# A change to a kernel

A Trainium2 kernel in Tile for eight cores. Each change is traced through the code before it is run; then its result is given, and at the end why.

## The inputs

From the reference program:

~~~python
D_MODEL = 1024
BATCH = 1
SEQ = 256
DEPTH = 2
N_MIXERS = 2
N_POOL_LAYERS = (DEPTH + 1) // 2
N_DN_LAYERS = DEPTH // 2
RMS_EPS = 1e-6
POOL_WINDOWS = (2, 4, 8, 16)
POOL_GROUPS = len(POOL_WINDOWS)
POOL_GROUP_DIM = D_MODEL // POOL_GROUPS
DN_HEAD_DIM = 128
DN_HEADS = D_MODEL // DN_HEAD_DIM
DN_KEY_DIM = DN_HEADS * DN_HEAD_DIM
DN_CONV = 4
DN_CHUNK = 64
DN_IN_DIM = 4 * DN_KEY_DIM + 2 * DN_HEADS
DENSE_FF = 2816
N_EXPERTS = 8
TOP_K = 2
EXPERT_FF = 3584
kernel_name = "hybrid_pool_gdn_moe_trunk"
_drawn_inputs = setup_float32
def setup_float32(seed: int = 0) -> dict:
    key = jax.random.key(0)
    ks = jax.random.split(key, 24)
    f32 = jnp.float32
    D = D_MODEL
    NP, ND = N_POOL_LAYERS, N_DN_LAYERS
    def nrm(k, shape, fan_in):
        return jax.random.normal(k, shape, f32) * (fan_in ** -0.5)
    def gain(k, shape):
        return 1.0 + 0.05 * jax.random.normal(k, shape, f32)
    dt = jnp.exp(jax.random.uniform(ks[10], (ND, DN_HEADS), f32,
                                    minval=math.log(1e-3), maxval=math.log(1e-1)))
    return {
        "x": jax.random.normal(ks[0], (BATCH, SEQ, D), f32),
        "norm_mix_g": gain(ks[1], (DEPTH, D)),
        "norm_ffn_g": gain(ks[2], (DEPTH, D)),
        "pool_w_in": nrm(ks[3], (NP, D, D), D),
        "pool_w_group": nrm(ks[4], (NP, POOL_GROUPS, POOL_GROUP_DIM, POOL_GROUP_DIM), POOL_GROUP_DIM),
        "pool_scale": gain(ks[5], (NP, D)),
        "dn_w_in": nrm(ks[6], (ND, D, DN_IN_DIM), D),
        "dn_conv_w": nrm(ks[7], (ND, DN_CONV, 3 * DN_KEY_DIM), DN_CONV),
        "dn_a_log": jnp.log(jax.random.uniform(ks[8], (ND, DN_HEADS), f32, minval=1.0, maxval=16.0)),
        "dn_dt_bias": dt + jnp.log(-jnp.expm1(-dt)),
        "dn_norm_g": gain(ks[9], (ND, DN_HEAD_DIM)),
        "dn_w_out": nrm(ks[11], (ND, DN_KEY_DIM, D), DN_KEY_DIM),
        "ffn_w_gate": nrm(ks[12], (NP, D, DENSE_FF), D),
        "ffn_w_up": nrm(ks[13], (NP, D, DENSE_FF), D),
        "ffn_w_down": nrm(ks[14], (NP, DENSE_FF, D), DENSE_FF),
        "moe_router_w": nrm(ks[15], (ND, D, N_EXPERTS), D),
        "moe_router_b": 0.01 * jax.random.normal(ks[16], (ND, N_EXPERTS), f32),
        "moe_w_gate": nrm(ks[17], (ND, N_EXPERTS, D, EXPERT_FF), D),
        "moe_w_up": nrm(ks[18], (ND, N_EXPERTS, D, EXPERT_FF), D),
        "moe_w_down": nrm(ks[19], (ND, N_EXPERTS, EXPERT_FF, D), EXPERT_FF),
        "final_norm_g": gain(ks[20], (D,)),
    }
def setup_float32(seed=0):
    import zlib
    import numpy as np
    out = dict(_drawn_inputs(seed))
    spreads = {}
    factors = {'moe_router_b': 2.815}
    for name, (base, spread) in spreads.items():
        noise = np.random.default_rng([zlib.crc32(name.encode()), seed]).standard_normal(out[name].shape)
        drawn = base * np.exp(spread * noise) if base else spread * noise
        out[name] = __import__('jax').numpy.asarray(drawn.astype(out[name].dtype))
    for name, factor in factors.items():
        out[name] = (out[name] * factor).astype(out[name].dtype)
    return out
def setup_inputs():
    return {k: jnp.asarray(v).astype(jnp.bfloat16) for k, v in setup_float32(0).items()}
~~~

## The kernel

This version passes the check below. Parts that the changes do not touch are left out, as marked.

~~~python
# ... lines 1 to 6 stand in the diff
BF = mybir.dt.bfloat16
I32 = mybir.dt.int32
OP = mybir.AluOpType
AF = mybir.ActivationFunctionType
GROUPS = [list(range(8))]
EPS = 1e-6
CAP = 96
def input_shard_spec():
# ... lines 15 to 28 left out
def _tables():
# ... lines 30 to 32 left out
    for c in range(8):
        w = (2, 4, 8, 16)[c // 2]
        for o in range(256):
            lo = max(0, o - w + 1)
            band[c, lo : o + 1, o] += 1.0 / min(o + 1, w)
# ... lines 38 to 40 left out
        mlow[c, :c] = 1
    return band.astype(bf), mlow
def kernel(tc, ins, outs):
    nc = tc.nc
    band_np, mlow_np = _tables()
    band_d = nc.inline_tensor(band_np, name="k_band")
    mlow_d = nc.inline_tensor(mlow_np, name="k_mlow")
    pid = nc.partition_id()
# ... lines 49 to 56 stand in the diff
            self.eng, self.held, self.last = eng, False, None
        def hold(self, on):
            self.held, self.last = on, None
        def __getattr__(self, name):
            f = getattr(self.eng, name)
            def call(*a, **kw):
                d = f(*a, **kw)
                if self.held:
                    if self.last is not None:
# ... lines 66 to 69 left out
    V, S, T, G = (Pinned(e) for e in (nc.vector, nc.scalar, nc.tensor, nc.gpsimd))
# ... lines 71 to 77 left out
    def act(*a, **kw):
        d = S.activation(*a, **kw)
        if tabled[0] is not None:
            link(d, tabled[0], mybir.DependencyClass.NoSync, "table")
        since.append(d)
        return d
    def table(name):
        p = S.preload_act_table_set(name)
        for d in since:
            link(p, d, mybir.DependencyClass.NoSync, "table")
        if tabled[0] is not None:
# ... lines 89 to 92 left out
    def wload(out_, in_, dep=None):
        d = nc.sync.dma_start(out=out_, in_=in_)
        if dep is not None:
            link(d, dep, mybir.DependencyClass.Sync, "pace")
        if last_w[0] is not None:
# ... lines 98 to 100 left out
    ident = persist.tile([128, 128], BF, name="ident")
# ... lines 102 to 104 left out
    hT = [persist.tile([128, 8, 256], BF, name="hT%d" % i, tag="hT", bufs=2) for i in range(2)]
    hown = persist.tile([128, 256], F32, name="hown")
    ones_1 = persist.tile([128, 128], BF, name="ones_1")
    ones8 = persist.tile([8, 128], F32, name="ones8")
    epsc = persist.tile([128, 1], F32, name="epsc")
# ... lines 110 to 115 left out
    def keep(t_, base, mult, pattern, fill, op=OP.is_ge):
        G.affine_select(out=t_, in_=t_, compare_op=op, fill=fill, base=base, pattern=pattern, channel_multiplier=mult)
    def upper(t_, strict, fill):
        keep(t_, -strict, -1, [[1, 128]], fill)
    def lower(t_, strict, fill):
        keep(t_, -strict, 1, [[-1, 128]], fill)
    def blocks(t_, n, fill):
        keep(t_, 0, 1, [[-n, 128 // n], [0, n]], fill)
        keep(t_, n - 1, -1, [[n, 128 // n], [0, n]], fill)
    G.memset(ident[:], 1.0)
    upper(ident[:], 0, 0.0)
    lower(ident[:], 0, 0.0)
    G.memset(epsc[:], EPS)
    G.memset(ones8[:], 1.0)
    early = tc.alloc_tile_pool(name="early", bufs=1, side="left")
    dn = tc.alloc_tile_pool(name="dn", bufs=1, side="right")
    rb = dn.tile([128, 256], F32, name="rb")
    lrow = dn.tile([128, 256], F32, name="lrow")
    lcol = dn.tile([128, 2], F32, name="lcol")
    sqo = dn.tile([128, 256], BF, name="sqo")
    table("natural_log_exp_and_others")
    def warm(n, dep, w=128):
        p_ = ptile([128, 128])
        for _ in range(2 * n):
            d = T.matmul(p_[:, 0:w], ones_1[:], ones_1[:, 0:w], start=True, stop=True)
            if dep is not None:
# ... lines 142 to 144 left out
    V.memset(ones_1[:], 1.0)
# ... lines 146 to 156 left out
    ng = dn.tile([128, 1], BF, name="ng")
    fgate = early.tile([128, 8, 352], BF, name="fgate")
    fup = early.tile([128, 8, 352], BF, name="fup")
    dwin = dn.tile([128, 8, 528], BF, name="dwin")
# ... lines 161 to 178 left out
    def gu_chunks(i, step=2):
        return [
            (t_[:, kk : kk + step], d_[:, kk : kk + step, 896 * i : 896 * i + 896])
            for kk in range(0, 8, step)
            for t_, d_ in ((gate_w[i], wg_d), (up_w[i], wu_d))
        ]
    def pump(n, dep):
        for _ in range(min(n, len(pending))):
            o_, i_ = pending.pop(0)
            wload(o_, i_, dep)
            dep = None
    for i in range(3):
        pending += gu_chunks(i)
    def mask(name, value, pool=dn):
        t_ = pool.tile([128, 128], BF, name=name)
        G.memset(t_[:], value)
        return t_
    NEG = -1e30
    uincl = mask("uincl", 1.0)
# ... lines 198 to 206 stand in the diff
    for t_, n in zip(bds, (16, 32, 64)):
        blocks(t_[:], n, 0.0)
    offs = [dn.tile([128, 128], BF, name="off%d" % n) for n in (16, 32, 64)]
    for i in range(3):
        G.tensor_tensor(offs[i][:], bds[i + 1][:], bds[i][:], OP.subtract)
    ustrict = mask("ustrict", 1.0, persist)
    upper(ustrict[:], 1, 0.0)
    iota = persist.tile([128, 128], BF, name="iota")
# ... lines 215 to 217 left out
    for t_ in sels:
        G.memset(t_[:], 0.0)
# ... lines 220 to 229 left out
    for e_ in (V, S, T):
        e_.hold(True)
    pg_ = ptile([128, 32], BF)
    px = [ptile([128, n, 256], BF) for n in (3, 3, 2)]
    def flip(tt):
        for k in range(8):
            T.transpose(px[k // 3][:, k % 3, tt * 128 : tt * 128 + 128], xs[:, tt, k * 128 : k * 128 + 128], ident[:])
    flip(0)
    T.transpose(pg_[:], grow[:], ident[0:32, 0:32])
    V.tensor_copy(gains[:], pg_[:])
    flip(1)
    for tt in range(2):
        act(junk[:], xs[:, tt, :], AF.Square, accum_out=ss0[:, tt : tt + 1])
    for k in range(8):
        if k > 5:
            act(xgT[:, k, :], px[k // 3][:, k % 3, :], AF.Copy, scale=mix_g0[:, k : k + 1])
        else:
            V.tensor_scalar(xgT[:, k, :], px[k // 3][:, k % 3, :], mix_g0[:, k : k + 1], None, OP.mult)
    act(r0[:], ss0[:], AF.Ln, scale=1.0 / 1024, bias=epsc[:])
    act(r0[:], r0[:], AF.Exp, scale=-0.5)
    pu = [ptile([128, 256]) for _ in range(2)]
    for tt in range(2):
# ... lines 252 to 254 left out
    for i, row in enumerate((16, 8, 24)):
# ... lines 256 to 259 left out
    ps = ptile([128, 256], BF)
    for tt in range(2):
        T.transpose(ps[:, tt * 128 : tt * 128 + 128], xo[:, tt, :], ident[:])
    V.tensor_scalar(u[:, 0, :], pu[0][:], r0[:, 0:1], None, OP.mult)
    act(u[:, 1, :], pu[1][:], AF.Copy, scale=r0[:, 1:2])
    act(xoT[:], ps[:], AF.Copy)
    xog = early.tile([128, 256], F32, name="xog")
    act(xog[:], ps[:], AF.Copy, scale=gown[:, 0:1])
    pm = [ptile([128, 256]) for _ in range(2)]
    for tt in range(2):
# ... lines 270 to 272 left out
    act(mT[:, 1, :], pm[1][:], AF.Copy)
# ... lines 274 to 276 left out
    def send0(t_):
        V.scalar_tensor_tensor(t_[:], pp[:], scg[:], xog[:], OP.mult, OP.add)
        V.scalar_tensor_tensor(hown[:], pp[:], scf[:], xoT[:], OP.mult, OP.add)
    def gained(i):
        t_ = persist.tile([128, 256], F32, name="hgain%d" % i, tag="hgain")
        G.tensor_scalar(t_[:], hown[:], gown[:, i : i + 1], None, OP.mult)
        return t_
    def resend(ps, i, hg):
        def f(t_):
            V.scalar_tensor_tensor(t_[:], ps[:], gown[:, i : i + 1], hg[:], OP.mult, OP.add)
            V.tensor_tensor(hown[:], ps[:], hown[:], OP.add)
        return f
    for e_ in (V, S, T):
        e_.hold(False)
    warm(5, mm)
    def share(i, dst, send, nwarm=0):
        rows.append(persist.tile([8, 256], F32, name="rows%d" % i, tag="rows", bufs=2))
# ... lines 294 to 297 left out
        p_ = ptile([1, 256])
        mm = T.matmul(p_[:], ones_1[:, 0:1], sqo[:], start=True, stop=True)
        if nwarm:
            warm(nwarm, mm)
        mark = act(rown[:], p_[:], AF.Copy)
        with tc.collective(replica_groups=GROUPS, shared_outs=[dst, rows[i][:]], sems=2) as cc:
            a = cc.remote_dma_broadcast_einops(dst, hsend[:], remote_sem=cc.sems[0], repeat="R p f -> S p R f")
            b = cc.remote_dma_broadcast_einops(rows[i][:], rown[:], remote_sem=cc.sems[1], repeat="R p f -> S (R p) f")
# ... lines 306 to 318 stand in the diff
        act(rc[:], lc[:], AF.Exp, scale=-0.5)
    zer = early.tile([128, 128], BF, name="zer")
    G.memset(zer[:], 0.0)
    mark = share(0, hT[0][:], send0, 10)
    pd = [ptile([128, 2, 256]) for _ in range(4)]
    for j in range(4):
        T.matmul(pd[j][:].rearrange("p a b -> p (a b)"), zer[:], pw[:, 0:2, :].rearrange("p a b -> p (a b)"), start=True, stop=False)
    win = ins["dn_w_in"][0]
    wload(fdown[:, 0:2, :], fd[0:256].rearrange("(p j) c -> p j c", j=2), mark)
    wload(dwin[:, :, 512:528], win[:, 4096:4112].rearrange("(k p) c -> p k c", p=128))
    wload(alog[:], ins["dn_a_log"].broadcast_to([128, 1]))
    wload(dtb[:], ins["dn_dt_bias"].broadcast_to([128, 1]))
    wload(crow[:], ins["dn_conv_w"][0].rearrange("j (s h c) -> (j s) h c", s=3, c=128)[:, bass.ds(pid, 1), :].rearrange("a o c -> a (o c)"))
    for s in (1, 2, 0, 3):
        wload(
            dwin[:, :, s * 128 : s * 128 + 128],
            win[:, s * 1024 : s * 1024 + 1024].rearrange("(k p) c -> p k c", p=128)[:, :, bass.ds(pid * 128, 128)],
        )
    pump(3, None)
    fact = early.tile([128, 3, 256], BF, name="fact")
    part = early.tile([128, 8, 256], BF, name="part")
    parts_in = early.tile([128, 8, 256], BF, name="parts_in")
    for e_ in (V, S, T):
        e_.hold(True)
    def ffn_in(m):
        n = min(128, 352 - 128 * m)
        ps = ptile([128, 2, 256])
        for i, w in enumerate((fgate, fup)):
            for k in range(8):
                T.matmul(ps[0:n, i, :], w[:, k, m:256:2] if m < 2 else w[:, k, 256:352], hT[0][:, k, :], start=k == 0, stop=k == 7)
        gu = early.tile([128, 2, 256], BF, name="gu", bufs=2)
        V.tensor_tensor(gu[0:n, 0], ps[0:n, 0], rb[0:n], OP.mult)
        V.tensor_tensor(gu[0:n, 1], ps[0:n, 1], rb[0:n], OP.mult)
        sg = early.tile([128, 256], BF, name="sg", bufs=2)
        act(sg[0:n], gu[0:n, 0, :], AF.Silu)
        return V.tensor_tensor(fact[0:n, m, :], sg[0:n], gu[0:n, 1, :], OP.mult)
    def ffn_out(m):
        n = min(128, 352 - 128 * m)
        for j in range(8):
            mm = T.matmul(pd[j // 2][:, j % 2, :], fdown[0:n, m, j * 128 : j * 128 + 128], fact[0:n, m, :], start=False, stop=m == 2 and j % 2 == 1)
            if m == 2 and j % 2:
                if j % 4 == 1:
                    V.tensor_copy(part[:, j - 1 : j + 1, :], pd[j // 2][:])
                else:
                    mark = act(part[:, j - 1 : j + 1, :], pd[j // 2][:], AF.Copy)
        return mm
    rms_row(0)
    table("silu_and_others")
    ffn_in(0)
    ffn_in(1)
    ffn_out(0)
    ffn_in(2)
    ffn_out(1)
    table("natural_log_exp_and_others")
    mm = ffn_out(2)
    for e_ in (V, S, T):
        e_.hold(False)
    with tc.collective(replica_groups=GROUPS, shared_outs=[parts_in[:]], sems=1) as cc:
        inc = cc.remote_dma_broadcast_einops(parts_in[:], part[:], remote_sem=cc.sems[0], rearrange="R p S f -> S p R f")
# ... lines 378 to 380 left out
    wload(ng[:], ins["dn_norm_g"].rearrange("o c -> c o"), mark)
# ... lines 382 to 386 left out
    ps = ptile([128, 256])
    for r in range(8):
        mm = T.matmul(ps[:], ident[:], parts_in[:, r, :], start=r == 0, stop=r == 7)
    warm(9, mm)
    send1 = resend(ps, 1, hg)
    mark = share(1, hT[1][:], send1, 11)
    early.release()
    latel = tc.alloc_tile_pool(name="latel", bufs=1, side="left", reuse_waits="tile")
# ... lines 395 to 397 left out
    def down_chunks(q, cuts=(0, 7, 14, 21, 28)):
        return [
            (down_w[q // 2][:, q % 2, a:b, :], wd_d[:, a:b, 256 * q : 256 * q + 256])
            for a, b in zip(cuts, cuts[1:])
# ... lines 402 to 407 left out
    idle(V.tensor_copy(dwab[:, :, 0], dwin[:, :, bass.ds(pid + 520, 1)].rearrange("p a o -> p (a o)")))
    idle(V.tensor_scalar(dwab[:, :, 1], dwin[:, :, bass.ds(pid + 512, 1)].rearrange("p a o -> p (a o)"), -1.0, None, OP.mult))
    expa = dn.tile([128, 2], F32, name="expa")
    idle(act(expa[:, 0:1], alog[:], AF.Exp))
    idle(V.tensor_scalar(expa[:, 1:2], expa[:, 0:1], -1.0, None, OP.mult))
    dtb2 = dn.tile([128, 2], F32, name="dtb2")
    G.memset(dtb2[:], 0.0)
    idle(V.tensor_copy(dtb2[:, 0:1], dtb[:]))
    cwf = dn.tile([128, 12], F32, name="cwf")
    ps = ptile([128, 12], BF)
    T.transpose(ps[:], crow[:], ident[0:12, 0:12])
    idle(V.tensor_copy(cwf[:], ps[:]))
    dg = dn.tile([128, 12, 128], BF, name="dg")
    for i in (1, 4, 7, 10):
        idle(V.tensor_scalar(dg[:, i, :], ident[:], cwf[:, i : i + 1], None, OP.mult))
    uneg = dn.tile([128, 128], F32, name="uneg")
    idle(V.tensor_scalar(uneg[:], uincl[:], expa[:, 1:2], None, OP.mult))
    aneg = dn.tile([128, 128], F32, name="aneg")
    idle(V.tensor_copy(aneg[:], expa[:, 1:2].broadcast_to([128, 128])))
    onesp = dn.tile([128, 2, 128], F32, name="onesp")
    G.memset(onesp[:, 0], 1.0)
    G.memset(onesp[:, 1], -1.0)
    spad = dn.tile([128, 3, 260], BF, name="spad")
    G.memset(spad[:], 0.0)
    epsq = dn.tile([128, 128], BF, name="epsq")
    G.memset(epsq[:], 128 * 128 * EPS)
    epso = dn.tile([128, 1], F32, name="epso")
    G.memset(epso[:], 128 * EPS * EPS)
    ngf = dn.tile([128, 1], F32, name="ngf")
    for i in (2, 5, 8, 11, 0, 3, 6, 9):
        idle(G.tensor_scalar(dg[:, i, :], ident[:], cwf[:, i : i + 1], None, OP.mult))
    pump(15, mark)
# ... lines 440 to 468 stand in the diff
    def sg_tile():
        return dn.tile([128, 256], F32, name="sge", tag="sge", bufs=2)
    def sg1(e_, src):
        act(e_[:], src, AF.Exp, scale=-1.0)
    def sg2(e_):
        act(e_[:], e_[:], AF.Ln, bias=1.0)
    def sg3(e_):
        act(e_[:], e_[:], AF.Exp, scale=-1.0)
    def dtile(name, w=128):
        return dn.tile([128, 2, w], BF, name=name)
    def evac(eng, dst, src):
        if eng is S:
# ... lines 481 to 749 stand in the diff
            )
        for e_ in (V, S, T):
            e_.hold(False)
        for tt in range(2):
            cc.wait_inc(cc.sems[tt], incs[tt], acquire=[oTs[:, tt]])
    warm(14, mm)
    pump(1, mark)
    pi = ptile([128, 128])
    T.matmul(pi[:], ones_1[:], ustrict[:], start=True, stop=True)
    idle(V.tensor_copy(iota[:], pi[:]))
    idle(V.tensor_reduce(m16[:], ident[:].rearrange("p (b i) -> p i b", i=16), mybir.AxisListType.X, OP.add))
    idle(V.tensor_reduce(m32[:], ident[:].rearrange("p (b i) -> p i b", i=32), mybir.AxisListType.X, OP.add))
    for tt in range(2):
# ... lines 763 to 767 left out
    ps = ptile([128, 256])
    for tt in range(2):
        for k in range(8):
            mm = T.matmul(ps[:, tt * 128 : tt * 128 + 128], dwout[:, k, :], oTs[:, tt, k, :], start=k == 0, stop=k == 7)
    warm(7, mm)
    send2 = resend(ps, 2, hg)
    hT.append(persist.tile([128, 8, 256], BF, name="hT2", tag="hT", bufs=2))
    mark = share(2, hT[2][:], send2, 16)
    dn.release()
    later = tc.alloc_tile_pool(name="later", bufs=1, side="right", reuse_waits="tile")
# ... lines 778 to 782 left out
    G.memset(idsel[:], 0.0)
    V.tensor_copy(idsel[:, bass.ds(pid * 128, 128)], ident[:])
# ... lines 785 to 794 left out
    extra = persist.tile([128, 2, 1024], BF, name="extra", tag="hT", bufs=2)
    rl = later.tile([128, 2], F32, name="rl")
    rms_col(2, rl)
    psl = ptile([128, 2, 9])
    for tt in range(2):
# ... lines 800 to 802 left out
    for tt in range(2):
        ps = ptile([128, 1024], BF)
        for k in range(8):
            mm = T.transpose(ps[:, k * 128 : k * 128 + 128], h3[:, k, tt * 128 : tt * 128 + 128], ident[:])
        act(hn[:, tt, :], ps[:], AF.Copy, scale=rc[:, tt : tt + 1])
# ... lines 808 to 813 left out
    for tt in range(2):
        V.scalar_tensor_tensor(L[:, tt, :], psl[:, tt, :], rc[:, tt : tt + 1], rbf[:], OP.mult, OP.add)
    for tt in range(2):
        V.scalar_tensor_tensor(eqm[:, tt, :], L[:, tt, 0:8], L[:, tt, 8:9], mlow[:], OP.is_equal, OP.mult)
        V.scalar_tensor_tensor(eqm[:, tt, :], L[:, tt, 0:8], L[:, tt, 8:9], eqm[:, tt, :], OP.is_gt, OP.add)
    V.tensor_reduce(rank[:], eqm[:], mybir.AxisListType.X, OP.add)
# ... lines 820 to 823 left out
    T.matmul(pspos[:, 1:2], ones_1[:], selb[:, 0:1], start=False, stop=True)
    T.matmul(pspos[:, 2:4], ones_1[:], selb[:], start=True, stop=True)
# ... lines 826 to 831 left out
    partA = persist.tile([128, 2, 768], BF, name="partA", tag="hT", bufs=2)
# ... lines 833 to 837 left out
        for tt in range(2):
            V.tensor_scalar(Pm[:, tt, :], iota[:, 0:CAP], pos_[:, tt : tt + 1], sel[:, tt : tt + 1], OP.is_equal, OP.mult)
    def gather():
        for half in range(2):
            px = ptile([128, 4, CAP])
            for k in range(4):
                for tt in range(2):
                    kk = 4 * half + k
                    g_ = T.matmul(px[:, k, :], hn[:, tt, kk * 128 : kk * 128 + 128], Pm[:, tt, :], start=tt == 0, stop=tt == 1)
            if half:
                act(X[:, 4:8, :], px[:], AF.Copy)
            else:
                V.tensor_copy(X[:, 0:4, :], px[:])
        return g_
    def gated():
        for tt in range(2):
            V.tensor_scalar(Pgm[:, tt, :], Pm[:, tt, :], gt[:, tt : tt + 1], None, OP.mult)
        pt = ptile([CAP, 256], BF)
        for tt in range(2):
            T.transpose(pt[:, tt * 128 : tt * 128 + 128], Pgm[:, tt, :], ident[:])
        V.tensor_copy(PgT[:], pt[:])
    def gate_up(lo=0, hi=28):
        for m in range(lo, hi, 2):
            pgu = ptile([128, 2, 2, CAP])
            for mm in range(2):
                i, c = (m + mm) // 7, ((m + mm) % 7) * 128
                for j, w in enumerate((gate_w, up_w)):
                    for k in range(8):
                        T.matmul(pgu[:, j, mm, :], w[i][:, k, c : c + 128], X[:, k, :], start=k == 0, stop=k == 7)
            sg = later.tile([128, 2, CAP], BF, name="sgm", bufs=2)
            act(sg[:], pgu[:, 0], AF.Silu)
            V.tensor_tensor(acts[:, m : m + 2, :], sg[:], pgu[:, 1], OP.mult)
    def down(q):
        pd = [ptile([128, CAP]) for _ in range(2)]
        for i in range(4):
            for j in range(2):
                for m in range(7 * i, 7 * i + 7):
                    T.matmul(pd[j][:], down_w[q // 2][:, q % 2, m, j * 128 : j * 128 + 128], acts[:, m, :], start=m == 0, stop=m == 27)
        yT = later.tile([128, 2, CAP], BF, name="yT", bufs=2)
        V.tensor_copy(yT[:, 0, :], pd[0][:])
        act(yT[:, 1, :], pd[1][:], AF.Copy)
        return yT
    def flipped(yT):
        pt = ptile([CAP, 256], BF)
        for j in range(2):
            T.transpose(pt[:, j * 128 : j * 128 + 128], yT[:, j, :], ident[:])
        ye = later.tile([CAP, 256], BF, name="ye", bufs=2)
        act(ye[:], pt[:], AF.Copy)
        return ye
    def seeded(q, more, main):
        c = slice(q * 256, q * 256 + 256)
        pp = [ptile([128, 256]) for _ in range(2)]
        for tt in range(2):
            if more:
                T.matmul(pp[tt][:], ident[:], extra[:, tt, c], start=True, stop=False)
# ... lines 893 to 895 left out
    def spread(ye, pp, dst, fresh):
        for tt in range(2):
            T.matmul(pp[tt][:], PgT[:, tt::2], ye[:], start=fresh, stop=True)
        V.tensor_copy(dst[:, 0, :], pp[0][:])
        act(dst[:, 1, :], pp[1][:], AF.Copy)
    def down_all(dsts, more, main):
# ... lines 902 to 907 left out
        pd = ptile([CAP, 256])
        for i in range(4):
            for m in range(7 * i, 7 * i + 7):
                T.matmul(pd[:], acts[:, m, :], down_w[1][:, 1, m, :], start=m == 0, stop=m == 27)
# ... lines 912 to 914 left out
        ye = later.tile([CAP, 256], BF, name="ye", bufs=2)
        V.tensor_copy(ye[:], pd[:])
        spread(ye, pp, dsts[3], fresh)
    choose(pos)
    V.tensor_tensor(cnt[:], pos[:, 2:3], pos[:, 3:4], OP.add)
# ... lines 920 to 922 left out
    for tt in range(2):
# ... lines 924 to 929 left out
    count = nc.values_load(cnt[0:1, 0:1], min_val=0, max_val=256)
# ... lines 931 to 962 left out
    pf = ptile([128, 256])
    for q in range(4):
        for tt in range(2):
            src = recvA[:, tt, q * 256 : q * 256 + 256] if q < 3 else recvB[:, tt, :]
# ... lines 967 to 979 left out
    with tc.collective(replica_groups=GROUPS, shared_outs=[fall[:]], sems=2) as cc:
        incs = []
        for h in range(2):
# ... lines 983 to 987 left out
            incs.append(cc.remote_dma_broadcast_einops(fall[p], fin[p], remote_sem=cc.sems[h], repeat="R p f -> S p R f"))
# ... lines 989 to 999 left out
~~~

## The check

Each version is built for the chip and then run in the instruction-level simulator with its race detector on. The run must end, and the outputs must be finite and agree with the reference within bounds. A version can fail by a data race, a semaphore race, a deadlock, NaN or inf, wrong values, a read of memory that it has not written, or a refusal by the build. The simulator fills memory that was never written with NaN and refuses most reads of bytes that still belong to an earlier tile. Tile gives a tile its slot at its first write; tiles of one tag take their slots in the order in which the code first writes them, while other ready work may be reordered; a deadlock over slots is found when the kernel is built.

## Change 1, to the kernel above

~~~diff
--- before.py
+++ after.py
@@ -1,6 +1,7 @@
 import numpy as np
 import ml_dtypes
 import concourse.bass as bass
+import itertools
 from concourse import mybir
 ALL = ("core_a", "core_b", "hbm")
 F32 = mybir.dt.float32
@@ -49,8 +50,10 @@
     x, out = ins["x"], outs[0]
     persist = tc.alloc_tile_pool(name="persist", bufs=1)
     psum = tc.alloc_tile_pool(name="psum", bufs=1, space=bass.MemoryType.PSUM)
-    def ptile(shape, dt=F32, tag="ps", bufs=7):
-        return psum.tile(shape, dt, tag=tag, bufs=bufs, name="ps")
+    turn = itertools.count()
+    def ptile(shape, dt=F32, b=None):
+        tag = "ps%d" % (next(turn) % 7 if b is None else b)
+        return psum.tile(shape, dt, tag=tag, bufs=1, name=tag)
     last_w = [None]
     class Pinned:
         def __init__(self, eng):
@@ -198,9 +201,9 @@
     upper(uincl[:], 0, 0.0)
     nlow = mask("nlow", 0.0)
     lower(nlow[:], 1, NEG)
-    nupb = mask("nupb", 0.0)
-    upper(nupb[:], 1, NEG)
-    blocks(nupb[:], 16, NEG)
+    nlowb = mask("nlowb", 0.0)
+    lower(nlowb[:], 1, NEG)
+    blocks(nlowb[:], 16, NEG)
     nupi = mask("nupi", 0.0)
     upper(nupi[:], 0, NEG)
     bds = [mask("bd%d" % n, 1.0) for n in (16, 32, 64, 128)]
@@ -306,13 +309,13 @@
             cc.wait_inc(cc.sems[0], a, acquire=[dst])
             cc.wait_inc(cc.sems[1], b, acquire=[rows[i][:]])
         return mark
-    def rms_row(i):
-        p_ = ptile([128, 256])
+    def rms_row(i, b=None):
+        p_ = ptile([128, 256], b=b)
         T.matmul(p_[:], ones8[:], rows[i][:], start=True, stop=True)
         act(lrow[:], p_[:], AF.Ln, scale=1.0 / 1024, bias=epsc[:])
         act(rb[:], lrow[:], AF.Exp, scale=-0.5)
-    def rms_col(i, lc):
-        p_ = ptile([128, 2])
+    def rms_col(i, lc, b=None):
+        p_ = ptile([128, 2], b=b)
         for tt in range(2):
             T.matmul(p_[:, tt : tt + 1], rows[i][:, tt * 128 : tt * 128 + 128], ones8[:, 0:1], start=True, stop=True)
         act(lc[:], p_[:], AF.Ln, scale=1.0 / 1024, bias=epsc[:])
@@ -440,29 +443,19 @@
     h2 = hT[1]
     def flat(t):
         return t[:].rearrange("p a b -> p (a b)")
-    def project(s):
-        p_ = ptile([128, 256])
-        for k in range(8):
-            T.matmul(p_[:], dwin[:, k, s * 128 : s * 128 + 128], h2[:, k, :], start=k == 0, stop=k == 7)
-        return p_
     def filler(n, w=128):
         for _ in range(n):
             T.matmul(wps[:, 0:w], ones_1[:], ones_1[:, 0:w], start=True, stop=True)
     def both(m):
         return m.unsqueeze(1).broadcast_to([128, 2, 128])
-    def coeff(ones, rhs, m_):
-        p_ = ptile([128, 2, 128])
+    def coeff(ones, rhs, m_, b):
+        p_ = ptile([128, 2, 128], b=b)
         T.matmul(flat(p_), ones, flat(rhs), start=True, stop=False)
         for tt in range(2):
             T.matmul(p_[:, tt, :], ident[:], m_, start=False, stop=tt == 1)
         return p_
-    def expo(name, p_, bias):
-        e_ = dn.tile([128, 2, 128], BF, name=name)
-        for tt in range(2):
-            act(e_[:, tt, :], p_[:, tt, :], AF.Exp, bias=bias[:, tt : tt + 1])
-        return e_
-    def conv(s):
-        p_ = ptile([128, 256])
+    def conv(s, b):
+        p_ = ptile([128, 256], b=b)
         for j in range(4):
             T.matmul(p_[:], dg[:, j * 3 + s, :], spad[:, s, 1 + j : 257 + j], start=j == 0, stop=j == 3)
         return p_
@@ -481,269 +474,282 @@
             act(dst, src, AF.Copy)
         else:
             V.tensor_copy(dst, src)
-    def evac2(eng, dst, src):
-        for tt in range(2):
-            evac(eng, dst[:, tt, :], src[:, tt, :])
     act3 = dn.tile([128, 3, 256], BF, name="act3")
     xab = dn.tile([128, 2, 2], F32, name="xab")
     nab = dn.tile([128, 2, 2], F32, name="nab")
     sp = dn.tile([128, 2, 2], F32, name="sp")
     nsb = dn.tile([128, 2], F32, name="nsb")
     a1 = dn.tile([128, 2, 128], F32, name="a1")
-    a2 = dn.tile([128, 2, 128], F32, name="a2")
     gcs = dn.tile([128, 3], F32, name="gcs")
     ngc = dn.tile([128, 2], F32, name="ngc")
     alc = dn.tile([128, 2], F32, name="alc")
-    sqk = dn.tile([128, 256], BF, name="sqk")
     sqq = dn.tile([128, 256], BF, name="sqq")
-    krow = lrow
-    kn = dn.tile([128, 256], BF, name="kn")
-    beta = dn.tile([128, 2], F32, name="beta")
+    ss = dn.tile([128, 2], F32, name="ss")
+    lss = dn.tile([128, 2], F32, name="lss")
+    nr2 = dn.tile([128, 2], F32, name="nr2")
+    betar = dn.tile([128, 2], F32, name="betar")
+    bgr = dn.tile([128, 1], F32, name="bgr")
     kds = dn.tile([128, 1], F32, name="kds")
-    bg1 = dn.tile([128, 1], F32, name="bg1")
     kdec = dn.tile([128, 128], BF, name="kdec")
-    bb = dn.tile([128, 384], BF, name="bb")
     wps = psum.tile([128, 128], F32, tag="wps", bufs=1, name="wps")
     for e_ in (V, S, T):
         e_.hold(True)
-    rms_row(1)
-    pk = project(1)
-    V.tensor_tensor(spad[:, 1, 4:260], pk[:], rb[:], OP.mult)
-    rms_col(1, lcol)
-    pab = ptile([128, 2, 2])
+    class Proj:
+        def __init__(self, s, b):
+            self.s, self.k, self.p = s, 0, ptile([128, 256], b=b)
+        def go(self, n):
+            for _ in range(n):
+                T.matmul(self.p[:], dwin[:, self.k, self.s * 128 : self.s * 128 + 128], h2[:, self.k, :], start=self.k == 0, stop=self.k == 7)
+                self.k += 1
+            return self
+    def spread_rms(s, p_):
+        V.tensor_tensor(spad[:, s, 4:260], p_[:], rb[:], OP.mult)
+    def pair(*shape):
+        return [dn.tile([128, *shape], BF, name="pair%d" % pair.n.__next__()) for _ in range(2)]
+    pair.n = iter(range(99))
+    ev2 = (V, S)
+    rms_col(1, lcol, b=2)
+    rms_row(1, b=0)
+    pk = Proj(1, 1).go(8).p
+    pab = ptile([128, 2, 2], b=3)
     for tt in range(2):
         for k in range(8):
             T.matmul(pab[:, tt, :], h2[:, k, tt * 128 : tt * 128 + 128], dwab[:, k, :], start=k == 0, stop=k == 7)
+    spread_rms(1, pk)
     for tt in range(2):
         V.scalar_tensor_tensor(xab[:, tt, :], pab[:, tt, :], rc[:, tt : tt + 1], dtb2[:], OP.mult, OP.add)
     V.scalar_tensor_tensor(nab[:], xab[:], -1.0, xab[:], OP.mult, OP.min)
-    pck = conv(1)
+    pck = conv(1, 4)
     ek = sg_tile()
     sg1(ek, pck[:])
     act(nab[:], nab[:], AF.Exp)
     sg2(ek)
     act(nab[:], nab[:], AF.Ln, bias=1.0)
     sg3(ek)
+    pv = Proj(2, 0).go(8).p
+    prq = Proj(0, 5)
     V.scalar_tensor_tensor(sp[:], xab[:], 0.0, nab[:], OP.max, OP.add)
     V.tensor_scalar(nsb[:], sp[:, :, 1], -1.0, None, OP.mult)
-    for tt in range(2):
-        V.tensor_scalar(a1[:, tt, :], uneg[:], sp[:, tt, 0:1], None, OP.mult)
-    pv = project(2)
-    filler(6)
-    pgc = ptile([128, 4])
+    V.tensor_scalar(a1[:, 0, :], uneg[:], sp[:, 0, 0:1], None, OP.mult)
+    act(a1[:, 1, :], uneg[:], AF.Copy, scale=sp[:, 1, 0:1])
+    pgc = ptile([128, 4], b=2)
     T.matmul(pgc[:, 0:2], uneg[:], sp[:, :, 0], start=True, stop=True)
     T.matmul(pgc[:, 2:3], aneg[:], sp[:, 0, 0:1], start=True, stop=True)
+    pe_ = [ptile([128, 128], b=b_) for b_ in (6, 1)]
+    for tt in range(2):
+        T.matmul(pe_[tt][:], ident[:], nlowb[:], start=True, stop=False)
+    for tt in range(2):
+        T.matmul(pe_[tt][:], onesp[:, 1], a1[:, tt, :], start=False, stop=True)
+    V.tensor_tensor(act3[:, 1, :], ek[:], pck[:], OP.mult)
     V.tensor_copy(gcs[:], pgc[:, 0:3])
-    V.tensor_scalar(ngc[:], pgc[:, 0:2], -1.0, None, OP.mult)
     V.tensor_tensor(alc[:], gcs[:, 0:2], nsb[:], OP.add)
-    pe_ = coeff(onesp[:, 1], a1, nlow[:])
-    V.tensor_tensor(act3[:, 1, :], ek[:], pck[:], OP.mult)
-    V.tensor_tensor(sqk[:], act3[:, 1, :], act3[:, 1, :], OP.mult)
-    filler(6)
-    pkn = ptile([128, 256])
-    T.matmul(pkn[:], ones_1[:], sqk[:], start=True, stop=True)
-    filler(7)
-    for tt in range(2):
-        V.scalar_tensor_tensor(a2[:, tt, :], ident[:], nsb[:, tt : tt + 1], a1[:, tt, :], OP.mult, OP.add)
-    act(krow[:], pkn[:], AF.Ln, bias=epsc[:])
-    act(krow[:], krow[:], AF.Exp, scale=-0.5)
-    pet = coeff(onesp[:, 0], a2, nupb[:])
-    E = expo("E", pe_, alc)
-    V.tensor_tensor(spad[:, 2, 4:260], pv[:], rb[:], OP.mult)
-    V.tensor_tensor(kn[:], act3[:, 1, :], krow[:], OP.mult)
-    pcv = conv(2)
-    psg = ptile([128, 2, 128])
+    V.tensor_scalar(ngc[:], gcs[:, 0:2], -1.0, None, OP.mult)
+    psg = [ptile([128, 128], b=b_) for b_ in (3, 4)]
     for tt in range(2):
         c = slice(tt * 128, tt * 128 + 128)
-        T.matmul(psg[:, tt, :], kn[:, c], kn[:, c], start=True, stop=True)
-    ETb = expo("ETb", pet, ngc)
+        T.matmul(psg[tt][:], act3[:, 1, c], act3[:, 1, c], start=True, stop=True)
+    Eb, E = pair(128), dtile("E")
+    for tt in range(2):
+        act(Eb[tt][:], pe_[tt][:], AF.Exp, bias=alc[:, tt : tt + 1])
+    spread_rms(2, pv)
+    pf = coeff(onesp[:, 1], a1, nlow[:], 2)
+    pcv = conv(2, 0)
+    dj = dn.tile([128, 128], F32, name="dj")
+    for tt in range(2):
+        V.tensor_tensor_reduce(dj[:], psg[tt][:], ident[:], 1.0, 0.0, OP.mult, OP.add, ss[:, tt : tt + 1])
+    V.tensor_scalar(nr2[:], ss[:], -1.0, -EPS, OP.mult, OP.add)
+    V.reciprocal(nr2[:], nr2[:])
+    for tt in range(2):
+        act(E[:, tt, :], pf[:, tt, :], AF.Exp, bias=alc[:, tt : tt + 1])
+    act(lss[:], ss[:], AF.Ln, bias=epsc[:])
+    Gs = dtile("Gs")
+    for tt in range(2):
+        act(Gs[:, tt, :], psg[tt][:], AF.Copy, scale=nr2[:, tt : tt + 1])
+    B1, N1 = pair(128), pair(128)
+    for tt in range(2):
+        V.scalar_tensor_tensor(B1[tt][:], psg[tt][:], nr2[:, tt : tt + 1], Eb[tt][:], OP.mult, OP.mult)
+    ptn = [ptile([128, 128], BF, b=b_) for b_ in (6, 1)]
+    for tt in range(2):
+        T.transpose(ptn[tt][:], B1[tt][:], ident[:])
+        evac(ev2[tt], N1[tt][:], ptn[tt][:])
+    prq.go(2)
+    C3 = [dtile("C%d" % n) for n in (16, 32, 64)]
+    for t_, o_ in zip(C3, offs):
+        G.tensor_tensor(t_[:], E[:], both(o_[:]), OP.mult)
+        G.tensor_tensor(t_[:], t_[:], Gs[:], OP.mult)
+    for tt in range(2):
+        act(betar[:, tt : tt + 1], lss[:, tt : tt + 1], AF.Exp, scale=-0.5, bias=nsb[:, tt : tt + 1])
+    act(bgr[:], lss[:, 1:2], AF.Exp, scale=-1.0, bias=alc[:, 1:2])
     ev = sg_tile()
     sg1(ev, pcv[:])
-    Eb = dtile("Eb")
-    V.tensor_tensor(Eb[:], E[:], both(bds[0][:]), OP.mult)
-    B1, N1, M = dtile("B1"), dtile("N1"), dtile("M")
-    for tt in range(2):
-        V.scalar_tensor_tensor(B1[:, tt, :], psg[:, tt, :], -1.0, Eb[:, tt, :], OP.mult, OP.mult)
-        V.scalar_tensor_tensor(N1[:, tt, :], psg[:, tt, :], -1.0, ETb[:, tt, :], OP.mult, OP.mult)
-    V.scalar_tensor_tensor(M[:], psg[:], -1.0, E[:], OP.mult, OP.mult)
-    C3 = [dtile("C%d" % n) for n in (16, 32, 64)]
-    for t_, o_ in zip(C3, offs):
-        G.tensor_tensor(t_[:], M[:], both(o_[:]), OP.mult)
-    def square(Bx, Nx, both=True):
-        pa = ptile([128, 2, 128])
-        pb = ptile([128, 2, 128]) if both else None
-        for tt in range(2):
-            T.matmul(pa[:, tt, :], Nx[:, tt, :], Bx[:, tt, :], start=True, stop=True)
-            if both:
-                T.matmul(pb[:, tt, :], Bx[:, tt, :], Nx[:, tt, :], start=True, stop=True)
-        return pa, pb
-    filler(10)
-    pa, pb = square(B1, N1)
-    B2, N2 = dtile("B2"), dtile("N2")
-    evac2(S, B2, pa)
-    evac2(V, N2, pb)
+    BN2 = pair(2, 128)
+    for tt, b_ in enumerate((4, 3)):
+        p_ = ptile([128, 2, 128], b=b_)
+        T.matmul(p_[:, 0, :], N1[tt][:], B1[tt][:], start=True, stop=True)
+        T.matmul(p_[:, 1, :], B1[tt][:], N1[tt][:], start=True, stop=True)
+        evac(ev2[tt], BN2[tt][:], p_[:])
     sg2(ev)
+    prq.go(3)
+    pqd = coeff(onesp[:, 0], a1, nupi[:], 2)
+    BN4, X1 = pair(2, 128), pair(128)
+    for tt, b_ in enumerate((6, 1)):
+        p_ = ptile([128, 2, 128], b=b_)
+        T.matmul(p_[:, 0, :], BN2[tt][:, 1, :], BN2[tt][:, 0, :], start=True, stop=True)
+        T.matmul(p_[:, 1, :], BN2[tt][:, 0, :], BN2[tt][:, 1, :], start=True, stop=True)
+        evac(ev2[tt], BN4[tt][:], p_[:])
+    for tt, b_ in enumerate((4, 3)):
+        p_ = ptile([128, 128], b=b_)
+        T.matmul(p_[:], ident[:], ident[:], start=True, stop=False)
+        T.matmul(p_[:], ident[:], N1[tt][:], start=False, stop=False)
+        T.matmul(p_[:], ident[:], BN2[tt][:, 1, :], start=False, stop=False)
+        T.matmul(p_[:], B1[tt][:], BN2[tt][:, 1, :], start=False, stop=True)
+        evac(ev2[tt], X1[tt][:], p_[:])
     sg3(ev)
-    pq_ = ptile([128, 256])
-    def qpart(lo, hi):
-        for k in range(lo, hi):
-            T.matmul(pq_[:], dwin[:, k, 0:128], h2[:, k, :], start=k == 0, stop=k == 7)
-    qpart(0, 4)
-    pa, pb = square(B2, N2)
-    px = ptile([128, 2, 128])
-    for tt in range(2):
-        T.matmul(px[:, tt, :], ident[:], ident[:], start=True, stop=False)
-        T.matmul(px[:, tt, :], ident[:], N1[:, tt, :], start=False, stop=False)
-        T.matmul(px[:, tt, :], ident[:], N2[:, tt, :], start=False, stop=False)
-        T.matmul(px[:, tt, :], B1[:, tt, :], N2[:, tt, :], start=False, stop=True)
-    B4, N4, X1 = dtile("B4"), dtile("N4"), dtile("X1")
-    evac2(S, B4, pa)
-    evac2(V, N4, pb)
-    evac2(V, X1, px)
+    prq.go(3)
+    BX = pair(2, 128)
+    for tt, b_ in enumerate((6, 1)):
+        p_ = ptile([128, 2, 128], b=b_)
+        T.matmul(p_[:, 0, :], BN4[tt][:, 1, :], BN4[tt][:, 0, :], start=True, stop=True)
+        T.matmul(p_[:, 1, :], ident[:], X1[tt][:], start=True, stop=False)
+        T.matmul(p_[:, 1, :], BN4[tt][:, 0, :], X1[tt][:], start=False, stop=True)
+        evac(ev2[tt], BX[tt][:], p_[:])
     V.tensor_tensor(act3[:, 2, :], ev[:], pcv[:], OP.mult)
-    act(beta[:], nsb[:], AF.Exp)
+    QD = dn.tile([128, 2, 128], BF, name="QD")
+    act(QD[:, 0, :], pqd[:, 0, :], AF.Exp, bias=ngc[:, 0:1])
+    filler(2)
+    P16 = pair(128)
+    for tt, b_ in enumerate((4, 3)):
+        p_ = ptile([128, 128], b=b_)
+        T.matmul(p_[:], ident[:], BX[tt][:, 1, :], start=True, stop=False)
+        T.matmul(p_[:], BX[tt][:, 0, :], BX[tt][:, 1, :], start=False, stop=True)
+        evac(ev2[tt], P16[tt][:], p_[:])
+    ptk = ptile([128, 4, 128], BF, b=0)
+    for tt in range(2):
+        c = slice(tt * 128, tt * 128 + 128)
+        T.transpose(ptk[:, tt, :], act3[:, 1, c], ident[:])
+        T.transpose(ptk[:, 2 + tt, :], act3[:, 2, c], ident[:])
+    bb0, bb1 = dn.tile([128, 128], BF, name="bb0"), dn.tile([128, 256], BF, name="bb1")
+    V.tensor_scalar(bb0[:], ptk[:, 2, :], betar[:, 0:1], None, OP.mult)
+    act(bb1[:, 128:256], ptk[:, 1, :], AF.Copy, scale=bgr[:])
+    V.tensor_scalar(bb1[:, 0:128], ptk[:, 3, :], betar[:, 1:2], None, OP.mult)
+    act(QD[:, 1, :], pqd[:, 1, :], AF.Exp, bias=ngc[:, 1:2])
+    bbs = (bb0, bb1)
+    ES, SY = pair(2, 128), [dn.tile([128, n], BF, name="sy%d" % n) for n in (256, 384)]
+    for tt, b_ in enumerate((2, 6)):
+        p_ = ptile([128, 2, 128], b=b_)
+        T.matmul(p_[:, 0, :], ident[:], ident[:], start=True, stop=False)
+        T.matmul(p_[:, 0, :], C3[0][:, tt, :], P16[tt][:], start=False, stop=True)
+        T.matmul(p_[:, 1, :], P16[tt][:], C3[1][:, tt, :], start=True, stop=True)
+        evac(ev2[tt], ES[tt][:], p_[:])
+    for tt, b_ in enumerate((1, 4)):
+        n = 256 + 128 * tt
+        p_ = ptile([128, n], b=b_)
+        T.matmul(p_[:, 0:128], P16[tt][:], C3[2][:, tt, :], start=True, stop=True)
+        T.matmul(p_[:, 128:n], P16[tt][:], bbs[tt][:], start=True, stop=True)
+        evac(ev2[tt], SY[tt][:], p_[:])
+    spread_rms(0, prq.p)
     act(kds[:], ngc[:, 0:1], AF.Exp, bias=gcs[:, 2:3])
-    act(bg1[:], alc[:, 1:2], AF.Exp)
-    qpart(4, 8)
-    pa, _ = square(B4, N4, False)
-    px = ptile([128, 2, 128])
-    for tt in range(2):
-        T.matmul(px[:, tt, :], ident[:], X1[:, tt, :], start=True, stop=False)
-        T.matmul(px[:, tt, :], B4[:, tt, :], X1[:, tt, :], start=False, stop=True)
-    B8, X2 = dtile("B8"), dtile("X2")
-    evac2(S, B8, pa)
-    evac2(V, X2, px)
-    V.tensor_tensor(spad[:, 0, 4:260], pq_[:], rb[:], OP.mult)
-    ptk = ptile([128, 4, 128], BF)
-    for tt in range(2):
-        T.transpose(ptk[:, tt, :], kn[:, tt * 128 : tt * 128 + 128], ident[:])
-    for tt in range(2):
-        T.transpose(ptk[:, 2 + tt, :], act3[:, 2, tt * 128 : tt * 128 + 128], ident[:])
-    act(bb[:, 256:384], ptk[:, 1, :], AF.Copy, scale=bg1[:])
-    px = ptile([128, 2, 128])
-    for tt in range(2):
-        T.matmul(px[:, tt, :], ident[:], X2[:, tt, :], start=True, stop=False)
-        T.matmul(px[:, tt, :], B8[:, tt, :], X2[:, tt, :], start=False, stop=True)
-    P16 = dtile("P16")
-    evac2(V, P16, px)
-    for tt in range(2):
-        act(bb[:, tt * 128 : tt * 128 + 128], ptk[:, 2 + tt, :], AF.Copy, scale=beta[:, tt : tt + 1])
-    V.tensor_scalar(kdec[:], ptk[:, 0, :], kds[:], None, OP.mult)
-    pcq = conv(0)
-    def rhs(y, tt):
-        return y[:, 0:128] if tt == 0 else y[:, 128:384]
-    pe, ps32, ps64 = (ptile([128, 2, 128]) for _ in range(3))
-    py = ptile([128, 384])
-    for tt in range(2):
-        T.matmul(pe[:, tt, :], ident[:], ident[:], start=True, stop=False)
-        T.matmul(pe[:, tt, :], C3[0][:, tt, :], P16[:, tt, :], start=False, stop=True)
-        T.matmul(ps32[:, tt, :], P16[:, tt, :], C3[1][:, tt, :], start=True, stop=True)
-    for tt in range(2):
-        T.matmul(ps64[:, tt, :], P16[:, tt, :], C3[2][:, tt, :], start=True, stop=True)
-    for tt in range(2):
-        T.matmul(rhs(py, tt), P16[:, tt, :], rhs(bb, tt), start=True, stop=True)
-    E16, S32, S64 = dtile("E16"), dtile("S32"), dtile("S64")
-    y16 = dn.tile([128, 384], BF, name="y16")
-    evac2(V, E16, pe)
-    evac2(S, S32, ps32)
-    evac(V, S64[:], ps64[:])
-    evac(S, y16[:], py[:])
+    act(kdec[:], ptk[:, 0, :], AF.Copy, scale=kds[:])
+    filler(2)
+    ES2, Y32 = pair(2, 128), [dn.tile([128, n], BF, name="y32%d" % n) for n in (128, 256)]
+    for tt, b_ in enumerate((3, 2)):
+        p_ = ptile([128, 2, 128], b=b_)
+        T.matmul(p_[:, 0, :], ident[:], ident[:], start=True, stop=False)
+        T.matmul(p_[:, 0, :], ES[tt][:, 1, :], ES[tt][:, 0, :], start=False, stop=True)
+        T.matmul(p_[:, 1, :], ES[tt][:, 0, :], SY[tt][:, 0:128], start=True, stop=True)
+        evac(ev2[tt], ES2[tt][:], p_[:])
+    for tt, b_ in enumerate((6, 1)):
+        n = 128 + 128 * tt
+        p_ = ptile([128, n], b=b_)
+        T.matmul(p_[:], ES[tt][:, 0, :], SY[tt][:, 128 : 128 + n], start=True, stop=True)
+        evac(ev2[tt], Y32[tt][:], p_[:])
+    pcq = conv(0, 5)
+    V.tensor_copy(ngf[:], ng[:])
     eq = sg_tile()
     sg1(eq, pcq[:])
-    pz = project(3)
-    pe, ps64 = (ptile([128, 2, 128]) for _ in range(2))
-    py = ptile([128, 384])
-    for tt in range(2):
-        T.matmul(pe[:, tt, :], ident[:], ident[:], start=True, stop=False)
-        T.matmul(pe[:, tt, :], S32[:, tt, :], E16[:, tt, :], start=False, stop=True)
-    for tt in range(2):
-        T.matmul(ps64[:, tt, :], E16[:, tt, :], S64[:, tt, :], start=True, stop=True)
-    for tt in range(2):
-        T.matmul(rhs(py, tt), E16[:, tt, :], rhs(y16, tt), start=True, stop=True)
-    E32, S64b = dtile("E32"), dtile("S64b")
-    y32 = dn.tile([128, 384], BF, name="y32")
-    evac2(V, E32, pe)
-    evac2(S, S64b, ps64)
-    evac(V, y32[:], py[:])
+    E64, Y64 = pair(128), [dn.tile([128, n], BF, name="y64%d" % n) for n in (128, 256)]
+    for tt, b_ in enumerate((4, 3)):
+        p_ = ptile([128, 128], b=b_)
+        T.matmul(p_[:], ident[:], ident[:], start=True, stop=False)
+        T.matmul(p_[:], ES2[tt][:, 1, :], ES2[tt][:, 0, :], start=False, stop=True)
+        evac(ev2[tt], E64[tt][:], p_[:])
+    for tt, b_ in enumerate((2, 6)):
+        n = 128 + 128 * tt
+        p_ = ptile([128, n], b=b_)
+        T.matmul(p_[:], ES2[tt][:, 0, :], Y32[tt][:], start=True, stop=True)
+        evac(ev2[tt], Y64[tt][:], p_[:])
+    pgr = ptile([128, 128], b=0)
+    T.matmul(pgr[:], onesp[:, 0], a1[:, 1, :], start=True, stop=True)
     sg2(eq)
     sg3(eq)
-    zr = dn.tile([128, 256], F32, name="zr")
-    V.tensor_copy(ngf[:], ng[:])
-    V.tensor_tensor(zr[:], pz[:], rb[:], OP.mult)
-    pqd = coeff(onesp[:, 0], a1, nupi[:])
-    pe = ptile([128, 2, 128])
-    py = ptile([128, 384])
-    for tt in range(2):
-        T.matmul(pe[:, tt, :], ident[:], ident[:], start=True, stop=False)
-        T.matmul(pe[:, tt, :], S64b[:, tt, :], E32[:, tt, :], start=False, stop=True)
-    for tt in range(2):
-        T.matmul(rhs(py, tt), E32[:, tt, :], rhs(y32, tt), start=True, stop=True)
-    E64 = dtile("E64")
-    y64 = dn.tile([128, 384], BF, name="y64")
-    evac2(V, E64, pe)
-    evac(S, y64[:], py[:])
-    V.tensor_tensor(act3[:, 0, :], eq[:], pcq[:], OP.mult)
-    G.tensor_tensor(sqq[:], act3[:, 0, :], act3[:, 0, :], OP.mult)
-    ez = sg_tile()
-    sg1(ez, zr[:])
-    QD = expo("QD", pqd, ngc)
-    pgr = ptile([128, 128])
-    T.matmul(pgr[:], onesp[:, 0], a1[:, 1, :], start=True, stop=True)
-    pv0 = ptile([128, 128])
-    T.matmul(pv0[:], E64[:, 0, :], y64[:, 0:128], start=True, stop=True)
-    pw1 = ptile([128, 128])
-    T.matmul(pw1[:], y64[:, 256:384], E64[:, 1, :], start=True, stop=True)
-    pq = ptile([128, 2, 128])
-    for tt in range(2):
-        c = slice(tt * 128, tt * 128 + 128)
-        T.matmul(pq[:, tt, :], kn[:, c], act3[:, 0, c], start=True, stop=True)
+    egr = dn.tile([128, 128], F32, name="egr")
+    act(egr[:], pgr[:], AF.Exp)
+    prz = Proj(3, 0)
+    pv0 = ptile([128, 128], b=1)
+    T.matmul(pv0[:], E64[0][:], Y64[0][:], start=True, stop=True)
     vn0 = dn.tile([128, 128], BF, name="vn0")
     V.tensor_copy(vn0[:], pv0[:])
+    pw1 = ptile([128, 128], b=4)
+    T.matmul(pw1[:], Y64[1][:, 128:256], E64[1][:], start=True, stop=True)
     w1 = dn.tile([128, 128], BF, name="w1")
     act(w1[:], pw1[:], AF.Copy, scale=-1.0)
-    egr = dn.tile([128, 128], F32, name="egr")
-    act(egr[:], pgr[:], AF.Exp)
-    pst = ptile([128, 128])
+    V.tensor_tensor(act3[:, 0, :], eq[:], pcq[:], OP.mult)
+    pst = ptile([128, 128], b=3)
     T.matmul(pst[:], kdec[:], vn0[:], start=True, stop=True)
-    pv1 = ptile([128, 128])
-    T.matmul(pv1[:], E64[:, 1, :], y64[:, 128:256], start=True, stop=False)
-    qkd = dn.tile([128, 2, 128], BF, name="qkd")
-    V.tensor_tensor(qkd[:, 0, :], pq[:, 0, :], QD[:, 0, :], OP.mult)
     st = dn.tile([128, 128], BF, name="st")
     V.tensor_copy(st[:], pst[:])
+    G.tensor_tensor(sqq[:], act3[:, 0, :], act3[:, 0, :], OP.mult)
+    pv1 = ptile([128, 128], b=2)
+    T.matmul(pv1[:], E64[1][:], Y64[1][:, 0:128], start=True, stop=False)
+    pq = ptile([128, 2, 128], b=5)
+    for tt in range(2):
+        c = slice(tt * 128, tt * 128 + 128)
+        T.matmul(pq[:, tt, :], act3[:, 1, c], act3[:, 0, c], start=True, stop=True)
     qg = dn.tile([128, 128], BF, name="qg")
     V.tensor_tensor(qg[:], act3[:, 0, 128:256], egr[:], OP.mult)
-    sg2(ez)
-    sg3(ez)
-    po = [ptile([128, 128]) for _ in range(2)]
-    T.matmul(po[0][:], vn0[:], qkd[:, 0, :], start=True, stop=True)
     T.matmul(pv1[:], w1[:], st[:], start=False, stop=True)
+    prz.go(2)
+    vn1 = dn.tile([128, 128], BF, name="vn1")
+    qkd = pair(128)
+    V.tensor_tensor(qkd[0][:], pq[:, 0, :], QD[:, 0, :], OP.mult)
+    V.tensor_copy(vn1[:], pv1[:])
+    V.tensor_tensor(qkd[1][:], pq[:, 1, :], QD[:, 1, :], OP.mult)
+    po = [ptile([128, 128], b=b_) for b_ in (6, 1)]
+    pn = [ptile([128, 128], b=b_) for b_ in (4, 3)]
+    T.matmul(po[0][:], vn0[:], qkd[0][:], start=True, stop=True)
     T.matmul(po[1][:], st[:], qg[:], start=True, stop=False)
-    vn1 = dn.tile([128, 128], BF, name="vn1")
-    V.tensor_tensor(qkd[:, 1, :], pq[:, 1, :], QD[:, 1, :], OP.mult)
-    V.tensor_copy(vn1[:], pv1[:])
-    T.matmul(po[1][:], vn1[:], qkd[:, 1, :], start=False, stop=True)
-    zg = dn.tile([128, 256], F32, name="zg")
-    V.scalar_tensor_tensor(zg[:], zr[:], ngf[:], ez[:], OP.mult, OP.mult)
+    prz.go(3)
+    T.matmul(po[1][:], vn1[:], qkd[1][:], start=False, stop=True)
+    prz.go(3)
     oT = dn.tile([128, 2, 128], BF, name="oT")
     osq = dn.tile([128, 256], BF, name="osq")
     oz = dn.tile([128, 256], F32, name="oz")
+    zr = dn.tile([128, 256], F32, name="zr")
     ro = lrow
-    pn = [ptile([128, 128]) for _ in range(2)]
     halves = [slice(0, 128), slice(128, 256)]
     for tt, c in enumerate(halves):
         act(osq[:, c], po[tt][:], AF.Square)
+    V.tensor_tensor(zr[:], prz.p[:], rb[:], OP.mult)
+    ez = sg_tile()
+    sg1(ez, zr[:])
+    for tt, c in enumerate(halves):
         T.matmul(pn[tt][:], epsq[:], sqq[:, c], start=True, stop=False)
         mm = T.matmul(pn[tt][:], ones_1[:], osq[:, c], start=False, stop=True)
+    sg2(ez)
+    act(ro[:, halves[0]], pn[0][:], AF.Ln, scale=1.0 / 128, bias=epso[:])
+    act(ro[:, halves[1]], pn[1][:], AF.Ln, scale=1.0 / 128, bias=epso[:])
+    sg3(ez)
+    V.tensor_scalar(zr[:], zr[:], ngf[:], None, OP.mult)
     for tt, c in enumerate(halves):
-        V.tensor_tensor(oz[:, c], po[tt][:], zg[:, c], OP.mult)
+        V.tensor_tensor(oz[:, c], po[tt][:], zr[:, c], OP.mult)
+    act(ro[:], ro[:], AF.Exp, scale=-0.5)
+    for tt, c in enumerate(halves):
+        V.tensor_tensor(oz[:, c], oz[:, c], ez[:, c], OP.mult)
     oTs = persist.tile([128, 2, 8, 128], BF, name="oTs", tag="hT", bufs=2)
     with tc.collective(replica_groups=GROUPS, shared_outs=[oTs[:]], sems=2) as cc:
         incs = []
         for tt in range(2):
             c = halves[tt]
-            act(ro[:, c], pn[tt][:], AF.Ln, scale=1.0 / 128, bias=epso[:])
-            act(ro[:, c], ro[:, c], AF.Exp, scale=-0.5)
             mark = V.tensor_tensor(oT[:, tt, :], oz[:, c], ro[:, c], OP.mult)
             incs.append(
                 cc.remote_dma_broadcast_einops(oTs[:, tt], oT[:, tt, :], remote_sem=cc.sems[tt], repeat="R p f -> S p R f")
~~~

### Trace

1. Hunks in the diff's order.
   - The import adds `itertools`.
   - `ptile` goes from one tag `ps` with 7 slots to seven tags `ps0`..`ps6` of one slot each. Calls without `b` take the next tag in rotation; calls with `b` take that tag.
   - `nupb` becomes `nlowb`, a [128,128] bf16 mask: lower, strict, inside blocks of 16.
   - `rms_row` and `rms_col` gain an optional `b`.
   - `project`, `expo` and `evac2` go; `coeff` and `conv` take a bank.
   - SBUF tiles: out go `a2`, `sqk`, `kn`, `beta`, `bg1`, `bb`; in come `ss`, `lss`, `nr2`, `betar`, `bgr`, `dj`, the `pair` tiles, `bb0`, `bb1`, `SY`, `Y32`, `Y64`.
   - The delta-net body is rewritten with explicit PSUM banks 0 to 6, and the norm of k is folded into `nr2`, `betar` and `bgr`. The output gate is reordered. The collective keeps its two semaphores and both `remote_dma_broadcast_einops` calls.

2. Bank count. Seven tags of one slot plus `wps` make eight banks, which is the Trainium skill's PSUM page figure of 8 banks of 2 KiB per partition. The largest tiles, such as `[128, 2, 256]` F32, are 2048 bytes. The space fits.

3. Does the explicit-bank section wait on itself? T, V and S are held in code order there, so it is enough that each new tile's first write follows, in code, the last read of that bank's earlier tile.
   - Bank 0: `rms_row(1, b=0)` is read by `act(lrow...)` before `Proj(2, 0).go(8)`. `pv` is read by `spread_rms(2, pv)` before `conv(2, 0)`. `pcv` is read for `act3[:, 2, :]` before `ptk`. `ptk` is last read for `kdec`, before `pgr`, and `pgr` by `egr` before `prz.go(2)`.
   - Bank 1: `pk` is read by `spread_rms(1, pk)` before `pe_[1]`; `pe_[1]` by `Eb` before `ptn[1]`; later uses are evacuated in turn.
   - Bank 2: `rms_col`, `pgc`, `pf`, `pqd`. `pqd`'s second half is read by `act(QD[:, 1, :]...)` before the `ES` loop takes bank 2. Then `ES2`, `Y64` and `pv1` follow evacuations.
   - Banks 3 and 4: `pab` is read for `xab`, and `pck` by `V.tensor_tensor(act3[:, 1, :], ek[:], pck[:], OP.mult)`, before `psg`. `psg` is last read by `B1` before the `BN2` loop.
   - Bank 5: `prq.p` is read by `spread_rms(0, prq.p)` before `conv(0, 5)`; `pcq` is read for `act3[:, 0, :]` before `pq`.
   - Bank 6: `pe_[0]`, `ptn[0]` and the later loops alternate write then evacuate; `po[0]` comes after `Y64[1]`.
   No cycle appears here.

4. Operands in the new body. `tensor_tensor_reduce` reads `psg[tt]` from PSUM and `ident` from SBUF; `B1` reads one PSUM tensor with `nr2` and `Eb` in SBUF. The PSUM page allows one PSUM tensor input for VectorE, so both hold. The G work on `C3` reads `E`, `offs` and `Gs`, all SBUF tiles from `dn`. `Gs` exists for that reason, since GpSimd cannot read PSUM. Nothing is found.

5. Writers before readers. `BN2[tt][:, 1, :]` is written by the whole-tile `evac`. `bb1` is filled in `[0:128]` and `[128:256]` before the `SY` loop. `SY[1]` has 384 columns: `[0:128]` is the C3 product and `[128:384]` the right-hand sides. `Y32[1]` takes 256 of them and `Y64[1]` the same; `Y64[1][:, 128:256]` feeds `pw1`. Each name has its writer. `pair.n` is set before the first `pair(...)` call.

6. Callers of `ptile` without `b`, outside the rewritten section, are also changed by the rotation. Formerly a new tile took any free one of seven slots; now it takes exactly the tag `turn % 7`, even when its earlier tile lives and other banks are free. Where does a long-lived tile span seven further allocations? The candidate is `pd = [ptile([128, 2, 256]) for _ in range(4)]` before the dense FFN. Is it still open when the counter returns to it?

7. Count, with the counter at n when `pd` is built:
   - `pd[0]`..`pd[3]` take n, n+1, n+2, n+3. Each is written at once by the `zer` matmul with `start=True, stop=False`, so each holds its bank.
   - No `ptile` stands among the loads, `pump(3, None)` and the tiles `fact`, `part`, `parts_in`.
   - `rms_row(0)` is called without `b`, so `p_ = ptile([128, 256], b=b)` takes n+4.
   - `ffn_in(0)`: `ps = ptile([128, 2, 256])` takes n+5.
   - `ffn_in(1)` takes n+6.
   - `ffn_out(0)` allocates nothing; it writes `pd[j // 2]`.
   - `ffn_in(2)` takes n+7, and (n+7) % 7 = n % 7: the tag of `pd[0]`.
   The lines from `pd` to `ffn_out(2)` are all printed, so no hidden call shifts this count. The value of n does not matter.

8. Is `pd[0]` free by then? It is read only in `ffn_out(2)`: under `if m == 2 and j % 2:`, at j = 1, `V.tensor_copy(part[:, j - 1 : j + 1, :], pd[j // 2][:])`. `ffn_out(0)` leaves it open, and `ffn_out(1)` and `ffn_out(2)` accumulate into it with `start=False`. The call order is `ffn_in(0)`, `ffn_in(1)`, `ffn_out(0)`, `ffn_in(2)`, `ffn_out(1)`, `ffn_out(2)`.

9. Can a reordering escape? The first matmul of `ffn_in(2)` into `ps` needs the slot of `pd[0]`. That slot is released after the `part` copy at j = 1. The copy needs the m = 2 matmuls into `pd[0]`, which read `fact[0:n, m, :]` with m = 2. `fact[0:n, 2, :]` is written only by the last line of `ffn_in(2)`, from `sg` and `gu`, which come from that same `ps`. The cycle is made of data and slot alone. The T hold adds a second one: `ffn_out(2)` follows `ffn_in(2)` on T. No schedule breaks it.

10. Did the old code avoid this? There four slots were held by `pd` and three remained for `rms_row(0)` and the three `ffn_in` tiles. The first of those is released after its `act(lrow...)` read, so `ffn_in(2)` had a slot. Eight tiles over seven slots were fine then; a fixed rotation gives the eighth the bank of the oldest tile, which is still live.

11. Other rotation users: `warm` tiles are written and left, and `px` of three, `pu` and `pm` of two are short-lived. Later sites such as `seeded` and `down_all` have some lines left out. They are not needed for the verdict.

12. Ranking. The rewritten delta-net section shows no fault in the accesses followed. The dense FFN, earlier in the kernel and untouched in text, has a certain cycle: `ffn_in(2)` waits for the bank of `pd[0]`, and `pd[0]` waits for `fact` from `ffn_in(2)`. A slot deadlock of this kind is found when the kernel is built, so the forecast is a deadlock.

Verdict before the run: it deadlocks (chance of passing: 3 in 100).

### Result

The version deadlocked.

~~~text
concourse.bass_interp.DeadlockException: Deadlock detected!
Tile ps0_466 (needed by I-467, InstMatmult from kernel.py::66) is waiting for a slot of tag 'ps0' (without tag= or offset=, a tile's tag is its name) of pool 'psum' (bufs=1); all of that tag's slots are held by ps0_384.
If the tiles on a line above must be live at the same time, raise bufs= for their tag or give some of them another tag.
Core 0, ins I-468, InstMatmult from kernel.py::66 deadlocked waiting for instruction I-467, InstMatmult from kernel.py::66 to start in instruction I-468
Core 0, ins I-469, InstMatmult from kernel.py::66 deadlocked waiting for instruction I-468, InstMatmult from kernel.py::66 to start in instruction I-469
~~~

## Trying a fix

Steps 7 to 9 found this fault. The message's ps0_384 is pd[0]. Counting tiles and instructions from it puts ps0_466, first written by I-467, at the ps of ffn_in(2), eight ptile calls on from pd[0] inclusive. A repair must give that tile a bank outside pd; the one rms_row(0) has finished with serves.

~~~diff
--- before.py
+++ after.py
@@ -324,5 +324,5 @@
     G.memset(zer[:], 0.0)
     mark = share(0, hT[0][:], send0, 10)
-    pd = [ptile([128, 2, 256]) for _ in range(4)]
+    pd = [ptile([128, 2, 256], b=b_) for b_ in range(4)]
     for j in range(4):
         T.matmul(pd[j][:].rearrange("p a b -> p (a b)"), zer[:], pw[:, 0:2, :].rearrange("p a b -> p (a b)"), start=True, stop=False)
@@ -346,5 +346,5 @@
     def ffn_in(m):
         n = min(128, 352 - 128 * m)
-        ps = ptile([128, 2, 256])
+        ps = ptile([128, 2, 256], b=(5, 6, 4)[m])
         for i, w in enumerate((fgate, fup)):
             for k in range(8):
@@ -366,5 +366,5 @@
                     mark = act(part[:, j - 1 : j + 1, :], pd[j // 2][:], AF.Copy)
         return mm
-    rms_row(0)
+    rms_row(0, b=4)
     table("silu_and_others")
     ffn_in(0)
~~~

pd keeps banks 0 to 3, and the three ffn_in tiles take 5, 6 and 4. Bank 4 is free for ffn_in(2) once act has read the tile of rms_row(0), so the cycle is gone and no bank is added. The rotation elsewhere runs with a shifted phase, harmless to spans under eight calls. The risk lies in left-out late sites such as down_all, and in numbers of the rewritten section that this deadlock hid. Chance of passing: 72 in 100.

The patched version passed the check.

The run confirms that pinning these eight tiles removes the cycle. The patched version was not run on a chip. It cures the fault, and the total is unchanged: seven banks for the seven tags and one for `wps`. It gives up the rotation for these tiles, and `ffn_in(2)` must wait for bank 4's earlier read. No run tested the three hunks apart, so pinning `pd` and `rms_row(0)` is not proven necessary. No other printed place shows the slip.

## Why change 1 failed

The deciding rule comes from the changed `ptile`: without `b`, a tile gets the tag `next(turn) % 7`, and each tag has `bufs=1`. A new tile therefore waits for one particular earlier tile, even when another bank is free. Before change 1 the same FFN lines were safe because seven slots shared one tag, so `ffn_in(2)` could take any free slot.

On a chip. The build stops while the instructions are being ordered, so no program exists and nothing reaches a chip.

The trace in hindsight. The forecast was right, and by the real cause. Steps 7, 8 and 9 decided it, and they hold. Step 7 leaned on the helpers `table` and `wload`, whose bodies are partly left out, so its "no hidden call shifts this count" says more than the listing shows. The run supports the count: moving the eighth tile off the banks of `pd` let the build finish. The bank walk of step 3 is supported by the patched version, which keeps those lines and passed.

To carry over. When a shared pool of slots becomes a fixed rotation of one-slot tags, count the allocations made while each long-lived accumulator is open. If the count returns to its tag before its last read, check whether that read waits for the new tile, through data or through an engine's held order.
